# Rescheduling of the per-tile MoE routing on the vector engine between the router jobs and the shared-expert jobs

A Trainium2 kernel in raw Bass, reviewed for correctness before it was run.

## The reference

~~~python
import jax
import jax.numpy as jnp
from jax import lax
import numpy as np
D_MODEL = 1024
BATCH = 1
SEQ = 512
DEPTH = 2
GRID_W = 64
CTX_LEN = 256
NORM_EPS = 1e-6
ROPE_BASE = 10000.0
N_MOD = 6
MLA_HEADS = 8
MLA_Q_LORA = 384
MLA_KV_LORA = 256
MLA_NOPE = 64
MLA_ROPE = 32
MLA_V = 64
MLA_WIDTH = MLA_HEADS * MLA_V
MLA_SCALE = (MLA_NOPE + MLA_ROPE) ** -0.5
ATTN_Q_BLOCK = 128
POOL_WINDOWS = (2, 4, 8, 16)
POOL_GROUPS = 4
POOL_GROUP_DIM = 128
POOL_WIDTH = POOL_GROUPS * POOL_GROUP_DIM
SWA_Q_HEADS = 8
SWA_KV_HEADS = 2
SWA_HEAD_DIM = 64
SWA_WINDOW = 128
SWA_BLOCK = 128
SWA_WIDTH = SWA_Q_HEADS * SWA_HEAD_DIM
SWA_SCALE = SWA_HEAD_DIM ** -0.5
N_BRANCHES = 3
IN_SPLITS = (MLA_Q_LORA, MLA_KV_LORA, MLA_ROPE, POOL_WIDTH, SWA_Q_HEADS * SWA_HEAD_DIM, SWA_KV_HEADS * SWA_HEAD_DIM, SWA_KV_HEADS * SWA_HEAD_DIM, N_BRANCHES * D_MODEL)
IN_OFFSETS = tuple(sum(IN_SPLITS[:j]) for j in range(len(IN_SPLITS) + 1))
IN_WIDTH = IN_OFFSETS[-1]
N_EXPERTS = 64
TOP_K = 8
N_GROUPS = 8
TOPK_GROUPS = 4
EXPERTS_PER_GROUP = N_EXPERTS // N_GROUPS
D_EXPERT = 256
D_SHARED = 256
ROUTED_SCALE = 2.5
MOE_BLOCK = 128
kernel_name = "hybrid_mla_pool_swa_moe_dit"
def rmsnorm(x, g):
    xf = x.astype(jnp.float32)
    y = xf * lax.rsqrt(jnp.mean(xf * xf, axis=-1, keepdims=True) + NORM_EPS)
    return (y * g.astype(jnp.float32)).astype(x.dtype)
def axial_rope_tables(n_tokens, rot_dim):
    rows = n_tokens // GRID_W
    t = jnp.arange(rows * GRID_W)
    row = (t // GRID_W).astype(jnp.float32)
    col = (t % GRID_W).astype(jnp.float32)
    n_freq = rot_dim // 4
    inv_freq = ROPE_BASE ** (-jnp.arange(n_freq, dtype=jnp.float32) / n_freq)
    ang_r = row[:, None] * inv_freq[None, :]
    ang_c = col[:, None] * inv_freq[None, :]
    return (jnp.cos(ang_r), jnp.sin(ang_r), jnp.cos(ang_c), jnp.sin(ang_c))
def apply_axial_rope(x, tabs):
    cos_r, sin_r, cos_c, sin_c = (t[None, :, None, :].astype(x.dtype) for t in tabs)
    r1, r2, c1, c2 = jnp.split(x, 4, axis=-1)
    return jnp.concatenate([r1 * cos_r - r2 * sin_r, r2 * cos_r + r1 * sin_r,
                            c1 * cos_c - c2 * sin_c, c2 * cos_c + c1 * sin_c], axis=-1)
def in_proj(h, w_in, first, last):
    y = h @ w_in[:, IN_OFFSETS[first]:IN_OFFSETS[last]]
    cuts = [IN_OFFSETS[j] - IN_OFFSETS[first] for j in range(first + 1, last)]
    return jnp.split(y, cuts, axis=-1)
def mla_queries(cq, g_q, w_uq):
    B, L, _ = cq.shape
    q = (rmsnorm(cq, g_q) @ w_uq).reshape(B, L, MLA_HEADS, MLA_NOPE + MLA_ROPE)
    return q[..., :MLA_NOPE], q[..., MLA_NOPE:]
def mla_keys(ckv, g_kv, w_ukv):
    B, L, _ = ckv.shape
    kv = (rmsnorm(ckv, g_kv) @ w_ukv).reshape(B, L, MLA_HEADS, MLA_NOPE + MLA_V)
    return kv[..., :MLA_NOPE], kv[..., MLA_NOPE:]
def mla_attend(q_nope, q_rope, k_nope, k_rope, v):
    s = jnp.einsum('bqhd,bkhd->bhqk', q_nope, k_nope) + jnp.einsum('bqhd,bkd->bhqk', q_rope, k_rope)
    p = jax.nn.softmax(s.astype(jnp.float32) * MLA_SCALE, axis=-1).astype(v.dtype)
    return jnp.einsum('bhqk,bkhd->bqhd', p, v)
def mla_latent_attention(q_nope, q_rope, k_nope, k_rope, v, ck_nope, ck_rope, cv):
    B, S = q_nope.shape[:2]
    nb = S // ATTN_Q_BLOCK
    kn = jnp.concatenate([ck_nope, k_nope], axis=1)
    kr = jnp.concatenate([ck_rope, k_rope], axis=1)
    vv = jnp.concatenate([cv, v], axis=1)
    def to_blocks(t):
        return jnp.moveaxis(t.reshape((B, nb, ATTN_Q_BLOCK) + t.shape[2:]), 1, 0)
    out = lax.map(lambda qb: mla_attend(qb[0], qb[1], kn, kr, vv), (to_blocks(q_nope), to_blocks(q_rope)))
    return jnp.moveaxis(out, 0, 1).reshape(B, S, MLA_WIDTH)
def multiscale_pool(u, w_pool, pool_scale):
    B, L, _ = u.shape
    uf = u.astype(jnp.float32)
    cs = jnp.pad(jnp.cumsum(uf, axis=1), ((0, 0), (1, 0), (0, 0)))
    t = jnp.arange(L)
    outs = []
    for j, w in enumerate(POOL_WINDOWS):
        lo = jnp.clip(t - w // 2, 0, L)
        hi = jnp.clip(t + w - w // 2, 0, L)
        cnt = (hi - lo).astype(jnp.float32)[None, :, None]
        sl = slice(j * POOL_GROUP_DIM, (j + 1) * POOL_GROUP_DIM)
        cs_g = cs[:, :, sl]
        outs.append((cs_g[:, hi] - cs_g[:, lo]) / cnt - uf[:, :, sl])
    pooled = jnp.concatenate(outs, axis=-1).astype(u.dtype).reshape(B, L, POOL_GROUPS, POOL_GROUP_DIM)
    mixed = jnp.einsum('blgc,gcd->blgd', pooled, w_pool).reshape(B, L, POOL_WIDTH)
    return mixed * pool_scale
def swa_latent_attention(q, k, v, kc, vc, sink):
    B, S = q.shape[:2]
    G = SWA_Q_HEADS // SWA_KV_HEADS
    nb = S // SWA_BLOCK
    qb = q.reshape(B, nb, SWA_BLOCK, SWA_KV_HEADS, G, SWA_HEAD_DIM)
    def band(t):
        tp = jnp.pad(t, ((0, 0), (SWA_BLOCK, SWA_BLOCK), (0, 0), (0, 0)))
        tp = tp.reshape(B, nb + 2, SWA_BLOCK, SWA_KV_HEADS, SWA_HEAD_DIM)
        return jnp.concatenate([tp[:, :-2], tp[:, 1:-1], tp[:, 2:]], axis=2)
    kb, vb = band(k), band(v)
    blk = jnp.arange(nb)[:, None, None]
    qpos = blk * SWA_BLOCK + jnp.arange(SWA_BLOCK)[None, :, None]
    kpos = (blk - 1) * SWA_BLOCK + jnp.arange(3 * SWA_BLOCK)[None, None, :]
    mask = (jnp.abs(qpos - kpos) <= SWA_WINDOW) & (kpos >= 0) & (kpos < S)
    s_band = jnp.einsum('bnqhgd,bnkhd->bnhgqk', qb, kb).astype(jnp.float32) * SWA_SCALE
    s_band = jnp.where(mask[None, :, None, None], s_band, -jnp.inf)
    s_ctx = jnp.einsum('bnqhgd,bchd->bnhgqc', qb, kc).astype(jnp.float32) * SWA_SCALE
    s_sink = jnp.broadcast_to(sink.astype(jnp.float32).reshape(1, 1, SWA_KV_HEADS, G, 1, 1), s_band.shape[:-1] + (1,))
    p = jax.nn.softmax(jnp.concatenate([s_band, s_ctx, s_sink], axis=-1), axis=-1).astype(v.dtype)
    n_band = 3 * SWA_BLOCK
    n_ctx = kc.shape[1]
    out = (jnp.einsum('bnhgqk,bnkhd->bnqhgd', p[..., :n_band], vb)
           + jnp.einsum('bnhgqc,bchd->bnqhgd', p[..., n_band:n_band + n_ctx], vc))
    return out.reshape(B, S, SWA_WIDTH)
def swa_context_attention(q, k, v, sink):
    B, C = q.shape[:2]
    G = SWA_Q_HEADS // SWA_KV_HEADS
    qg = q.reshape(B, C, SWA_KV_HEADS, G, SWA_HEAD_DIM)
    s = jnp.einsum('bqhgd,bkhd->bhgqk', qg, k).astype(jnp.float32) * SWA_SCALE
    s_sink = jnp.broadcast_to(sink.astype(jnp.float32).reshape(1, SWA_KV_HEADS, G, 1, 1), s.shape[:-1] + (1,))
    p = jax.nn.softmax(jnp.concatenate([s, s_sink], axis=-1), axis=-1)[..., :-1].astype(v.dtype)
    return jnp.einsum('bhgqk,bkhd->bqhgd', p, v).reshape(B, C, SWA_WIDTH)
def merge_branches(gate_logits, y_mla, y_pool, y_swa, w_br_mla, w_br_pool, w_br_swa, w_out):
    g_mla, g_pool, g_swa = jnp.split(jax.nn.sigmoid(gate_logits), N_BRANCHES, axis=-1)
    merged = g_mla * (y_mla @ w_br_mla) + g_pool * (y_pool @ w_br_pool) + g_swa * (y_swa @ w_br_swa)
    return merged @ w_out
def token_mixers(h_lat, h_ctx, ctx_out, w_in, g_mla_q, g_mla_kv, w_mla_uq, w_mla_ukv, w_pool, pool_scale,
                 swa_sink, w_br_mla, w_br_pool, w_br_swa, w_out, rope_mla, rope_swa):
    B, S, _ = h_lat.shape
    C = h_ctx.shape[1]
    cq, ckv, kr, u, qs, ks, vs, gl = in_proj(h_lat, w_in, 0, 8)
    q_nope, q_rope = mla_queries(cq, g_mla_q, w_mla_uq)
    k_nope, v_mla = mla_keys(ckv, g_mla_kv, w_mla_ukv)
    q_rope = apply_axial_rope(q_rope, rope_mla)
    k_rope = apply_axial_rope(kr[:, :, None, :], rope_mla)[:, :, 0, :]
    qs = apply_axial_rope(qs.reshape(B, S, SWA_Q_HEADS, SWA_HEAD_DIM), rope_swa)
    ks = apply_axial_rope(ks.reshape(B, S, SWA_KV_HEADS, SWA_HEAD_DIM), rope_swa)
    vs = vs.reshape(B, S, SWA_KV_HEADS, SWA_HEAD_DIM)
    if ctx_out:
        ccq, cckv, ckr, cu, cqs, cks, cvs, cgl = in_proj(h_ctx, w_in, 0, 8)
    else:
        cckv, ckr = in_proj(h_ctx, w_in, 1, 3)
        cks, cvs = in_proj(h_ctx, w_in, 5, 7)
    ck_nope, cv_mla = mla_keys(cckv, g_mla_kv, w_mla_ukv)
    cks = cks.reshape(B, C, SWA_KV_HEADS, SWA_HEAD_DIM)
    cvs = cvs.reshape(B, C, SWA_KV_HEADS, SWA_HEAD_DIM)
    y_mla = mla_latent_attention(q_nope, q_rope, k_nope, k_rope, v_mla, ck_nope, ckr, cv_mla)
    y_pool = multiscale_pool(u, w_pool, pool_scale)
    y_swa = swa_latent_attention(qs, ks, vs, cks, cvs, swa_sink)
    y_lat = merge_branches(gl, y_mla, y_pool, y_swa, w_br_mla, w_br_pool, w_br_swa, w_out)
    if not ctx_out:
        return y_lat, None
    cq_nope, cq_rope = mla_queries(ccq, g_mla_q, w_mla_uq)
    cy_mla = mla_attend(cq_nope, cq_rope, ck_nope, ckr, cv_mla).reshape(B, C, MLA_WIDTH)
    cy_pool = multiscale_pool(cu, w_pool, pool_scale)
    cy_swa = swa_context_attention(cqs.reshape(B, C, SWA_Q_HEADS, SWA_HEAD_DIM), cks, cvs, swa_sink)
    y_ctx = merge_branches(cgl, cy_mla, cy_pool, cy_swa, w_br_mla, w_br_pool, w_br_swa, w_out)
    return y_lat, y_ctx
def moe_ffn(h, w_router, router_bias, w_eg, w_eu, w_ed, w_sg, w_su, w_sd):
    T, D = h.shape
    scores = jax.nn.sigmoid((h @ w_router).astype(jnp.float32))
    sel = scores + router_bias.astype(jnp.float32)
    grp_score = lax.top_k(sel.reshape(T, N_GROUPS, EXPERTS_PER_GROUP), 2)[0].sum(-1)
    grp_idx = lax.top_k(grp_score, TOPK_GROUPS)[1]
    grp_mask = jnp.any(grp_idx[:, :, None] == jnp.arange(N_GROUPS)[None, None, :], axis=1)
    sel = jnp.where(jnp.repeat(grp_mask, EXPERTS_PER_GROUP, axis=1), sel, -jnp.inf)
    idx = lax.top_k(sel, TOP_K)[1]
    wts = jnp.take_along_axis(scores, idx, axis=1)
    wts = wts / jnp.sum(wts, axis=-1, keepdims=True) * ROUTED_SCALE
    A = T * TOP_K
    flat_e = idx.reshape(-1)
    flat_w = wts.reshape(-1)
    order = jnp.argsort(flat_e)
    sorted_e = flat_e[order]
    counts = jnp.bincount(flat_e, length=N_EXPERTS)
    padded = (counts + MOE_BLOCK - 1) // MOE_BLOCK * MOE_BLOCK
    pad_end = jnp.cumsum(padded)
    pad_start = pad_end - padded
    start = jnp.cumsum(counts) - counts
    dest = pad_start[sorted_e] + jnp.arange(A) - start[sorted_e]
    n_rows = -(-(A + N_EXPERTS * (MOE_BLOCK - 1)) // MOE_BLOCK) * MOE_BLOCK
    n_blocks = n_rows // MOE_BLOCK
    row_tok = jnp.full((n_rows,), T, jnp.int32).at[dest].set((order // TOP_K).astype(jnp.int32))
    row_w = jnp.zeros((n_rows,), h.dtype).at[dest].set(flat_w[order].astype(h.dtype))
    block_e = jnp.minimum(jnp.searchsorted(pad_end, jnp.arange(n_blocks) * MOE_BLOCK, side='right'), N_EXPERTS - 1)
    h_pad = jnp.concatenate([h, jnp.zeros((1, D), h.dtype)], axis=0)
    def expert_block(args):
        tok, e = args
        xb = h_pad[tok]
        return (jax.nn.silu(xb @ w_eg[e]) * (xb @ w_eu[e])) @ w_ed[e]
    y = lax.map(expert_block, (row_tok.reshape(n_blocks, MOE_BLOCK), block_e)).reshape(n_rows, D)
    routed = jnp.zeros((T + 1, D), h.dtype).at[row_tok].add(y * row_w[:, None])[:T]
    shared = (jax.nn.silu(h @ w_sg) * (h @ w_su)) @ w_sd
    return routed + shared
def setup_inputs(seed: int = 0) -> dict:
    key = jax.random.key(seed)
    ks = jax.random.split(key, 32)
    f32 = jnp.float32
    def nrm(k, shape, scale):
        return jax.random.normal(k, shape, f32) * scale
    L = DEPTH
    return {
        "x": nrm(ks[0], (BATCH, SEQ, D_MODEL), 1.0),
        "c": nrm(ks[1], (BATCH, D_MODEL), 1.0),
        "ctx": nrm(ks[2], (BATCH, CTX_LEN, D_MODEL), 1.0),
        "c_ctx": nrm(ks[3], (D_MODEL,), 1.0),
        "w_mod": nrm(ks[4], (L, D_MODEL, N_MOD * D_MODEL), 0.5 * D_MODEL ** -0.5),
        "b_mod": nrm(ks[5], (L, N_MOD * D_MODEL), 0.02),
        "g_mix": 1.0 + nrm(ks[6], (L, D_MODEL), 0.05),
        "g_ffn": 1.0 + nrm(ks[7], (L, D_MODEL), 0.05),
        "w_in": nrm(ks[8], (L, D_MODEL, IN_WIDTH), D_MODEL ** -0.5),
        "g_mla_q": 1.0 + nrm(ks[9], (L, MLA_Q_LORA), 0.05),
        "g_mla_kv": 1.0 + nrm(ks[10], (L, MLA_KV_LORA), 0.05),
        "w_mla_uq": nrm(ks[11], (L, MLA_Q_LORA, MLA_HEADS * (MLA_NOPE + MLA_ROPE)), MLA_Q_LORA ** -0.5),
        "w_mla_ukv": nrm(ks[12], (L, MLA_KV_LORA, MLA_HEADS * (MLA_NOPE + MLA_V)), MLA_KV_LORA ** -0.5),
        "w_pool": nrm(ks[13], (L, POOL_GROUPS, POOL_GROUP_DIM, POOL_GROUP_DIM), POOL_GROUP_DIM ** -0.5),
        "pool_scale": 1.0 + nrm(ks[14], (L, POOL_WIDTH), 0.1),
        "swa_sink": nrm(ks[15], (L, SWA_Q_HEADS), 0.5),
        "w_br_mla": nrm(ks[16], (L, MLA_WIDTH, D_MODEL), MLA_WIDTH ** -0.5),
        "w_br_pool": nrm(ks[17], (L, POOL_WIDTH, D_MODEL), POOL_WIDTH ** -0.5),
        "w_br_swa": nrm(ks[18], (L, SWA_WIDTH, D_MODEL), SWA_WIDTH ** -0.5),
        "w_out": nrm(ks[19], (L, D_MODEL, D_MODEL), D_MODEL ** -0.5),
        "w_router": nrm(ks[20], (L, D_MODEL, N_EXPERTS), D_MODEL ** -0.5),
        "router_bias": nrm(ks[21], (L, N_EXPERTS), 0.01),
        "w_exp_gate": nrm(ks[22], (L, N_EXPERTS, D_MODEL, D_EXPERT), D_MODEL ** -0.5),
        "w_exp_up": nrm(ks[23], (L, N_EXPERTS, D_MODEL, D_EXPERT), D_MODEL ** -0.5),
        "w_exp_down": nrm(ks[24], (L, N_EXPERTS, D_EXPERT, D_MODEL), D_EXPERT ** -0.5),
        "w_sh_gate": nrm(ks[25], (L, D_MODEL, D_SHARED), D_MODEL ** -0.5),
        "w_sh_up": nrm(ks[26], (L, D_MODEL, D_SHARED), D_MODEL ** -0.5),
        "w_sh_down": nrm(ks[27], (L, D_SHARED, D_MODEL), D_SHARED ** -0.5),
        "g_final": 1.0 + nrm(ks[28], (D_MODEL,), 0.05),
    }
def reference(x, c, ctx, c_ctx, w_mod, b_mod, g_mix, g_ffn, w_in, g_mla_q, g_mla_kv, w_mla_uq, w_mla_ukv,
              w_pool, pool_scale, swa_sink, w_br_mla, w_br_pool, w_br_swa, w_out, w_router, router_bias,
              w_exp_gate, w_exp_up, w_exp_down, w_sh_gate, w_sh_up, w_sh_down, g_final):
    B, S, D = x.shape
    C = ctx.shape[1]
    rope_mla = axial_rope_tables(S, MLA_ROPE)
    rope_swa = axial_rope_tables(S, SWA_HEAD_DIM)
    xc = ctx
    for i in range(DEPTH):
        last = i == DEPTH - 1
        mod_lat = (jax.nn.silu(c) @ w_mod[i] + b_mod[i])[:, None, :]
        mod_ctx = (jax.nn.silu(c_ctx) @ w_mod[i] + b_mod[i])[None, None, :]
        sh1, sc1, gt1, sh2, sc2, gt2 = jnp.split(mod_lat, N_MOD, axis=-1)
        csh1, csc1, cgt1, csh2, csc2, cgt2 = jnp.split(mod_ctx, N_MOD, axis=-1)
        h_lat = rmsnorm(x, g_mix[i]) * (1 + sc1) + sh1
        h_ctx = rmsnorm(xc, g_mix[i]) * (1 + csc1) + csh1
        y_lat, y_ctx = token_mixers(h_lat, h_ctx, not last, w_in[i], g_mla_q[i], g_mla_kv[i], w_mla_uq[i],
                                    w_mla_ukv[i], w_pool[i], pool_scale[i], swa_sink[i], w_br_mla[i],
                                    w_br_pool[i], w_br_swa[i], w_out[i], rope_mla, rope_swa)
        x = x + gt1 * y_lat
        f_lat = (rmsnorm(x, g_ffn[i]) * (1 + sc2) + sh2).reshape(B * S, D)
        moe_args = (w_router[i], router_bias[i], w_exp_gate[i], w_exp_up[i], w_exp_down[i],
                    w_sh_gate[i], w_sh_up[i], w_sh_down[i])
        if last:
            x = x + gt2 * moe_ffn(f_lat, *moe_args).reshape(B, S, D)
        else:
            xc = xc + cgt1 * y_ctx
            f_ctx = (rmsnorm(xc, g_ffn[i]) * (1 + csc2) + csh2).reshape(B * C, D)
            f_out = moe_ffn(jnp.concatenate([f_lat, f_ctx], axis=0), *moe_args)
            x = x + gt2 * f_out[:B * S].reshape(B, S, D)
            xc = xc + cgt2 * f_out[B * S:].reshape(B, C, D)
    return rmsnorm(x, g_final)
_drawn_inputs = setup_inputs
def setup_inputs(seed=0):
    import zlib
    import numpy as np
    out = dict(_drawn_inputs(seed))
    spreads = {}
    factors = {'g_mla_q': 8.0, 'g_mla_kv': 3.198, 'swa_sink': 24.019}
    for name, (base, spread) in spreads.items():
        noise = np.random.default_rng([zlib.crc32(name.encode()), seed]).standard_normal(out[name].shape)
        drawn = base * np.exp(spread * noise) if base else spread * noise
        out[name] = jnp.asarray(drawn.astype(out[name].dtype))
    for name, factor in factors.items():
        out[name] = (out[name] * factor).astype(out[name].dtype)
    return out
~~~

## The kernel before

This version passed the check below.

Parts that the change does not touch are left out, as marked.

~~~python
from contextlib import ExitStack
import concourse.bass as bass
from concourse import mybir
F32, BF16, I32 = mybir.dt.float32, mybir.dt.bfloat16, mybir.dt.int32
ALU, ACT, AX = mybir.AluOpType, mybir.ActivationFunctionType, mybir.AxisListType
P = 128
D, DEPTH, SEQ, CTX = 1024, 2, 512, 256
DK = D // P
TOK = CTX + SEQ
NT, CT = TOK // P, CTX // P
EPS = 1e-6
QL, KVL, ROPE, POOLW, SWQ, SWKV = 384, 256, 32, 512, 512, 128
OFF_CQ, OFF_CKV, OFF_U, OFF_QS, OFF_KS, OFF_G = 0, 384, 672, 1184, 1696, 1952
HEADS, NOPE, VD, HD = 8, 64, 64, 64
MLA_SCALE, SWA_SCALE = (NOPE + ROPE) ** -0.5, HD ** -0.5
E, DE, TOPK, GROUPS, KEEP = 64, 256, 8, 8, 4
ROUTED = 2.5
NEG = -1e30
UW = 800
UC, UL = 8, 8 + CTX + 16
MAXB = TOK // P
TABN = 120
UNROLL = 4
HROW = D + E
RING, SLOT = 3, 4096
NVEC = 73
V_B, V_GM, V_GF, V_PS, V_GQ, V_GKV = 0, 48, 56, 64, 68, 71
CONSTS = {}
# ... lines 29 to 34 left out
NCONST = _at
# ... lines 36 to 38 left out
def max_blocks(l):
    return (len(active(l)) * P * TOPK + E * (P - 1)) // P
def max_turns(l):
    return -(-max_blocks(l) // UNROLL) * UNROLL
# ... lines 43 to 45 left out
def make_plan():
# ... lines 47 to 75 left out
    def attention(l, br):
        items = [(t, h) for t in active(l) for h in range(HEADS)]
        late = []
        add("S", l, br, 0, drain="act" if br == "m" else "dve")
        for i in range(len(items) + 2):
            if l == 0 and br == "s" and i in (16, 32):
                more_modulation()
            if i + 1 < len(items):
                add("S", l, br, i + 1, drain="act" if br == "m" else "dve")
            if i < len(items):
                add("T", l, br, i, drain="act" if i % 2 else "dve")
            for t in late:
                add("yT", l, br, t, drain="act")
            late = []
            if 1 <= i <= len(items):
                add("PV", l, br, i - 1)
                if items[i - 1][1] == HEADS - 1:
# ... lines 93 to 99 left out
    for l in range(DEPTH):
        A = active(l)
# ... lines 102 to 155 left out
        for i, t in enumerate(A):
            if i == len(A) - 1:
                for u in A:
                    add("pos", l, u, drain="dve")
# ... lines 160 to 168 left out
def build(nc, x, c, ctx, c_ctx, w_mod, b_mod, g_mix, g_ffn, w_in, g_mla_q, g_mla_kv, w_mla_uq, w_mla_ukv, w_pool,
          pool_scale, swa_sink, w_br_mla, w_br_pool, w_br_swa, w_out, w_router, router_bias, w_exp_gate, w_exp_up,
          w_exp_down, w_sh_gate, w_sh_up, w_sh_down, g_final, consts, mask, rope_mla, rope_swa, out):
    H = nc.dram_tensor("h_rows", [TOK + P, HROW], F32, kind="Internal").ap()
    ACC = [nc.dram_tensor(f"acc{i}", [TOK + P, D], F32, kind="Internal").ap() for i in range(2)]
    XS = nc.dram_tensor("x_saved", [TOK, D], F32, kind="Internal").ap()
    jobs, names, panels = make_plan()
    panel_no = {p[0]: n for n, p in enumerate(panels)}
    with ExitStack() as stack:
        def sb(name, n, dt=F32, rows=P):
            return stack.enter_context(nc.sbuf_tensor(name, [rows, n], dt))
        def sem(name):
            return stack.enter_context(nc.semaphore(name))
        XA = sb("region_x", 6144)
        HT = sb("region_h", 6144)
        Q = sb("region_q", 6144)
        K = sb("region_k", 6144)
        VY = sb("region_v", 6144)
        C = sb("region_c", 4608)
# ... lines 188 to 199 left out
        AB = sb("AB", DEPTH * 32)
# ... lines 201 to 218 left out
        XT = XA[:].rearrange("p (t d) -> p t d", t=NT)
# ... lines 220 to 225 left out
        XN = Q[:].rearrange("p (t d) -> p t d", t=NT)
# ... lines 227 to 230 left out
        QT = Q[:].rearrange("p (h n) -> p h n", h=HEADS)
        KT = K[:].rearrange("p (h n) -> p h n", h=HEADS)
        V = VY[:, 0:3072].rearrange("p (t n) -> p t n", t=NT)
# ... lines 234 to 238 left out
        Y = {"m": Ym, "s": Ys}
# ... lines 240 to 242 left out
        QS = Q[:, 0:3072].rearrange("p (c n) -> p c n", c=4)
        KK = Q[:, 3072:4608].rearrange("p (c n) -> p c n", c=2)
        VS = Q[:, 4608:5376].rearrange("p (t n) -> p t n", t=NT)
        KS = Q[:, 5376:6144]
        U = K[:, 0:4 * UW].rearrange("p (c n) -> p c n", c=4)
        UT = K[:, 4 * UW:6 * UW].rearrange("p (c n) -> p c n", c=2)
        MG = K[:].rearrange("p (k n) -> p k n", k=DK)
        SG = C[:, 0:1536].rearrange("p (a n) -> p a n", a=2)
        mtmp = C[:, 1536:3072].rearrange("p (a n) -> p a n", a=2)
        BC = {("A2", 0): Q[:, 0:1024], ("A2", 1): Q[:, 1024:2048], ("B2", 0): Q[:, 2048:3072],
# ... lines 253 to 266 left out
        WSL = [K, VY]
# ... lines 268 to 270 left out
        PS = stack.enter_context(nc.psum_tensor("ps", [P, 4096], F32))
        slot = [PS[:, 1024 * i:1024 * i + 1024] for i in range(3)]
        OB = [PS[:, 3072:3584], PS[:, 3584:4096]]
# ... lines 274 to 298 left out
        L = [{n: sem(f"{n}_{l}") for n in ("wgu0", "wgu1", "wdn0", "wdn1", "gu_done", "tr_done", "hT_done", "idx_done",
# ... lines 300 to 329 left out
        def tile_no(l, br, t):
            return (2 * NT if l else 0) + (len(active(l)) if br == "s" else 0) + active(l).index(t)
        def column(l, which, s, k):
            if which in ("A1", "A2"):
# ... lines 334 to 337 left out
        def norm_no(l, i):
            return [0, 1 + NT, 2 + NT + len(active(1))][l] + i + 1
        def roped_no(l, what):
            return 8 * l + {"k": 1, 0: 2, 1: 3, "s": 8}[what]
# ... lines 342 to 355 left out
        def _(sp):
# ... lines 357 to 421 left out
            for l in range(DEPTH):
                A = active(l)
# ... lines 424 to 470 left out
                for i, t in enumerate(A):
                    g = i + (len(active(0)) if l else 0)
                    if i >= 2:
                        sp.wait_ge(combined, g - 1)
# ... lines 475 to 480 left out
                else:
                    for i, t in enumerate(A):
                        sp.wait_ge(fin_ready, i + 1)
                        sp.dma_start(out[0, (t - CT) * P:(t - CT + 1) * P, :], XT[:, t, :]).then_inc(s_out, 16)
                    sp.wait_ge(s_out, 16 * len(A))
        @block.tensor
        def _(pe):
# ... lines 488 to 496 left out
            def project(ps, weight, src, everything, rows=P):
                pieces = [(0, 0, TOK // 2), (512, TOK // 2, TOK // 2)] if everything else [(0, CTX, SEQ)]
                for at, tok, n in pieces:
                    for k in range(len(weight)):
                        last = mm(ps[0:rows, at:at + n], weight[k], src[k][:, tok:tok + n],
                                  start=k == 0, stop=k == len(weight) - 1)
                return last
            def turn(ps, tiles):
# ... lines 505 to 508 left out
            def moe(l, part):
# ... lines 510 to 512 left out
                A = active(l)
                def slots_of(n, count):
                    pe.wait_ge(sl["oh_ready"], count)
                    for i, t in enumerate(A):
                        last = mm(m_i, oh[:, n % 2, t, :], tokb[:, 3 * t:3 * t + 3], start=i == 0, stop=i == len(A) - 1)
                    last.then_inc(sl["idx_done"], 1)
                def turn_tokens(s, gathered):
# ... lines 520 to 567 left out
            for job in jobs:
                kind, a = job.kind, job.args
                if job.drain:
                    ps = slot[job.slot]
                    if len(fills) >= 3:
                        pe.wait_ge(drained[fills[-3].drain], fills[-3].count)
                    fills.append(job)
# ... lines 575 to 595 left out
                elif kind in ("cq", "ckv", "kr", "qs", "ks"):
                    l = a[0]
                    col, width, key = {"cq": (0, 384, "cq"), "ckv": (0, 288, "ckv"), "kr": (256, 288, "ckv"),
                                       "qs": (0, 512, "qs"), "ks": (0, 256, "ks")}[kind]
                    col += P * a[1] if len(a) > 1 else 0
                    w = chunks(panel((key, l)), DK, width)
                    rows = ROPE if kind == "kr" else P
# ... lines 603 to 659 left out
                elif kind == "T":
# ... lines 661 to 663 left out
                    else:
                        pe.wait_ge(exp_ready, exp_no(l, i))
                    n = len(key_tiles(l, br, i))
                    last = turn(ps, [(j * P, Pb[:, i % 2, j * P:j * P + P]) for j in range(n)])
                elif kind == "PV":
# ... lines 669 to 675 left out
                    for j, kt in enumerate(ks):
                        v = V[:, kt, VD * h:VD * h + VD] if br == "m" else VS[:, kt, HD * (h // 4):HD * (h // 4) + HD]
                        last = mm(OB[g % 2][:, VD * h:VD * h + VD], PTb[:, i % 2, j * P:j * P + P], v,
                                  start=j == 0, stop=j == len(ks) - 1)
                    if h == HEADS - 1:
                        last.then_inc(o_full, 1)
# ... lines 682 to 698 left out
                elif kind in ("u", "pm"):
# ... lines 700 to 708 left out
                    for col, n in ((0, SEQ), (512, CTX))[:2 if l < DEPTH - 1 else 1]:
                        for k in range(len(ws)):
                            last = mm(ps[:, col:col + n], ws[k], xs[k][:, at[col]:at[col] + n],
                                      start=k == 0, stop=k == len(ws) - 1)
                elif kind in ("g", "b"):
                    l, n2, b, cc = a
# ... lines 715 to 773 left out
                elif kind == "pos":
                    l, t = a
                    A = active(l)
# ... lines 777 to 779 left out
                elif kind == "cnt":
                    A = active(a[0])
# ... lines 782 to 801 left out
        def _(act):
            A_ = nc.scalar.activation
# ... lines 804 to 830 left out
            for job in jobs:
# ... lines 832 to 915 left out
                elif kind == "T" and mine:
                    n = P * len(key_tiles(l, a[1], a[2]))
                    last = copy(PTb[:, a[2] % 2, 0:n], ps[:, 0:n])
                elif kind == "yT":
# ... lines 920 to 983 left out
        def _(dve):
# ... lines 985 to 994 left out
            def inv_mean(out_, in_, n):
                link(ts(out_, in_, 1.0 / n, EPS, ALU.mult, ALU.add))
                return vec.reciprocal(out_, out_)
            def route(l, t):
                sc = scores[:, t * E:t * E + E]
                sel, t1, t2, t3 = (rt[:, i * E:i * E + E] for i in range(4))
# ... lines 1001 to 1033 left out
            def moe(l, part):
                sl = L[l]
                A = active(l)
                a0 = A[0]
                n_blocks = dve.value_load(tab[0:1, 2 * TABN:2 * TABN + 1], min_val=1, max_val=max_blocks(l))
                def one_hot(n, s):
                    e = dve.value_load(tab[0:1, bass.ds(n, 1)], min_val=0, max_val=E - 1)
                    b = dve.value_load(tab[0:1, bass.ds(n + TABN, 1)], min_val=0, max_val=MAXB - 1)
                    a, _ = CONSTS["slot1"]
                    slots = con[:, bass.ds(a + b * P, P)].unsqueeze(1).broadcast_to([P, len(A), P])
                    rows = posm[:, a0 * E:NT * E].rearrange("p (t e) -> p t e", e=E)[:, :, bass.ds(e, 1)]
                    tt(oh[:, s, a0:NT, :], slots, rows.broadcast_to([P, len(A), P]), ALU.is_equal)\
                        .then_inc(sl["oh_ready"], 1)
                    return e
# ... lines 1048 to 1098 left out
            def combine(l):
                A = active(l)
# ... lines 1101 to 1109 left out
                    dve.wait_ge(s_gfin, 16)
                    for i, t in enumerate(A):
                        dve.wait_ge(ssq_ready, norm_no(l + 1, i))
                        inv_mean(ssq[:, t:t + 1], ssq[:, t:t + 1], D).then_inc(var_ready, 1)
                        dve.wait_ge(rstd_ready, norm_no(l + 1, i))
                        stt(XT[:, t, :], XT[:, t, :], rstd[:, t:t + 1], BC["A2", 0], ALU.mult, ALU.mult)\
                            .then_inc(fin_ready, 1)
            vec.memset(cT[:], 0.0).then_inc(cT_zero, 1)
            dve.wait_ge(s_con, 16)
            vec.tensor_copy(onesb[:], cst("ones"))
            vec.tensor_copy(trib[:], cst("tri"))
            vec.tensor_copy(tokb[:], cst("tokid"))
            dve.wait_ge(s_mask, 16)
            dve.wait_ge(sink_neg, 1)
            vec.tensor_copy(masks[:], K[:, 0:MASK + MASK2])
            vec.memset(zero[:], 0.0).then_inc(s_zero, 1)
            for job in jobs:
                kind, a, ps = job.kind, job.args, slot[job.slot] if job.drain else None
                mine = job.drain == "dve"
                l = a[0] if a else 0
                last = None
                if (kind, a) in (("mod", (0, 0)), ("h", (1, 0))):
                    dve.wait_ge(ssq_ready, norm_no(l, 0))
                    inv_mean(ssq[:, 0:NT], ssq[:, 0:NT], D).then_inc(var_ready, 1)
                    dve.wait_ge(rstd_ready, norm_no(l, 0))
                    for t in range(NT):
                        ts(XN[:, t, :], XT[:, t, :], rstd[:, t:t + 1], None, ALU.mult).then_inc(xn_ready, 1)
                if mine:
                    dve.wait_ge(filled, job.fill)
                if kind == "vec":
                    last = vec.tensor_copy(vecT[:, l * NVEC:l * NVEC + NVEC], ps[:, 0:NVEC])
                elif kind == "mod":
                    if a[1] == 0:
                        after(dve, "vec", l)
                    at = l * 96 + 8 * a[1]
                    b4 = vecT[:, l * NVEC + V_B + 4 * a[1]:l * NVEC + V_B + 4 * a[1] + 4]
                    last = tt(modT[:, at:at + 8].rearrange("p (j s) -> p j s", s=2),
                              ps[:, 0:8].rearrange("p (j s) -> p j s", s=2), b4.unsqueeze(2).broadcast_to([P, 4, 2]), ALU.add)
                    if a[1] in (3, 11):
                        last.then_inc(drained["dve"], 1)
                        last = None
                        dve.wait_ge(drained["dve"], job.count)
                        i, g, m = (0, V_GM, 1) if a[1] == 3 else (1, V_GF, 4)
                        gain = vecT[:, l * NVEC + g:l * NVEC + g + DK].unsqueeze(2).broadcast_to([P, DK, 2])
                        ins = stt(AB[:, l * 32 + 16 * i:l * 32 + 16 * i + 16].rearrange("p (k s) -> p k s", s=2),
                                  modT[:, l * 96 + 16 * m:l * 96 + 16 * m + 16].rearrange("p (k s) -> p k s", s=2),
                                  1.0, gain, ALU.add, ALU.mult)
                        ins.then_inc(setup_dve, 1)
                elif kind == "h" and mine:
                    k = a[1]
                    if k == 1:
                        dve.wait_ge(setup_dve, 2 * l + 1)
                    for at, tok, n, s in ((0, CTX, SEQ, 0), (512, 0, CTX, 1)):
                        last = ts(hT[:, k, tok:tok + n], ps[:, at:at + n], column(l, "A1", s, k), column(l, "sh1", s, k),
                                  ALU.mult, ALU.add)
                elif kind in ("rq", "rk"):
                    i = int(kind == "rk")
                    ev = full(l, kind) or bool(i)
                    v = sview(rb[:, i, :], ev)
                    ts(v, pview(ps, ev), 1.0 / (KVL if i else QL), EPS, ALU.mult, ALU.add).then_inc(drained["dve"], 1)
                    dve.wait_ge(drained["dve"], job.count)
                    vec.reciprocal(v, v).then_inc(rms_rec, 1)
                    dve.wait_ge(rms_sqrt, 2 * l + 2 - i)
                    n, buf, g0 = (2, ckvT, V_GKV) if i else (3, cqT, V_GQ)
                    for k in range(n):
                        y = sview(buf[:, k, :], ev)
                        ins = stt(y, y, vecT[:, l * NVEC + g0 + k:l * NVEC + g0 + k + 1], v, ALU.mult, ALU.mult)
                    ins.then_inc(cn_ready, 1)
                elif kind == "krp":
                    dve.wait_ge(s_csm, 16 * (l + 1))
                    rotate(kr, ps, cs_m, 32).then_inc(roped, 1)
                    dve.wait_ge(roped, roped_no(l, "k"))
                elif kind == "qrp":
                    rotate(qr[:, a[1], :], ps, cs_m).then_inc(roped, 1)
                    dve.wait_ge(roped, roped_no(l, a[1]))
                elif kind in ("qsp", "ksp"):
                    if kind == "qsp" and a[1] == 0:
                        dve.wait_ge(s_css, 16 * (l + 1))
                    rotate(QS[:, a[1], :] if kind == "qsp" else KS, ps, cs_s).then_inc(roped, 1)
                    dve.wait_ge(roped, 8 * l + (4 + a[1] if kind == "qsp" else 8))
                elif kind in ("qn", "kn") and mine:
                    T_, ev = (QT, full(l, kind)) if kind == "qn" else (KT, True)
                    for hh in range(2):
                        last = ts(sview(T_[0:64, 2 * a[1] + hh, :], ev), pview(ps[64 * hh:64 * hh + 64, :], ev, 64),
                                  -MLA_SCALE if kind == "qn" else 1.0, None, ALU.mult)
                elif kind == "v" and mine:
                    last = vec.tensor_copy(V[:, a[1], :], ps[:, 0:512])
                elif kind == "S":
                    _, br, i = a
                    t, h, at, parts = attn(l, br, i)
                    w = sum(n for _, _, n in parts)
                    g = tile_no(l, br, t)
                    dve.wait_ge(filled, job.fill)
                    b1 = nb[:, 8 * (g % 2) + h:8 * (g % 2) + h + 1]
                    if br == "m":
                        vec.tensor_reduce(b1, ps[:, 0:w], AX.X, ALU.min).then_inc(max_ready, 1)
                    else:
                        if t < CT:
                            band = masks[:, MASK - CTX:MASK]
                        elif t == NT - 1:
                            band = masks[:, MASK:MASK + MASK2]
                        else:
                            band = masks[:, MASK - w:MASK]
                        ns = sink[:, (2 * l + 1) * HEADS + h:(2 * l + 1) * HEADS + h + 1]
                        vec.tensor_tensor_reduce(Pb[:, i % 2, 0:w], ps[:, at:at + w], band, 1.0, ns, ALU.add, ALU.min,
                                                 b1).then_inc(drained["dve"], 1)
                        if h == HEADS - 1:
                            dve.wait_ge(drained["dve"], job.count)
                            tt(nb[:, 16 + 8 * (g % 2):24 + 8 * (g % 2)], nb[:, 8 * (g % 2):8 * (g % 2) + 8],
                               sink[:, 2 * l * HEADS:(2 * l + 1) * HEADS], ALU.add).then_inc(sink_sum, 1)
                elif kind == "T" and mine:
                    n = P * len(key_tiles(l, a[1], a[2]))
                    last = vec.tensor_copy(PTb[:, a[2] % 2, 0:n], ps[:, 0:n])
                elif kind == "PV" and a[2] % HEADS == HEADS - 1:
                    _, br, i = a
                    t = attn(l, br, i)[0]
                    g = tile_no(l, br, t)
                    dve.wait_ge(o_full, g + 1)
                    d8, r8 = den[:, 8 * (g % 2):8 * (g % 2) + 8], rden[:, 8 * (g % 2):8 * (g % 2) + 8]
                    if br == "s":
                        dve.wait_ge(sink_exp, sink_no(l, t))
                        link(tt(d8, d8, nb[:, 16 + 8 * (g % 2):24 + 8 * (g % 2)], ALU.add))
                    link(vec.reciprocal(r8, d8))
                    tt(ytok[:, g % 2, :].rearrange("p (h n) -> p h n", h=HEADS), OB[g % 2].rearrange("p (h n) -> p h n", h=HEADS),
                       r8.unsqueeze(2).broadcast_to([P, HEADS, VD]), ALU.mult).then_inc(o_drained, 1)
                elif kind == "pm":
                    g = a[1]
                    sc = vecT[:, l * NVEC + V_PS + g:l * NVEC + V_PS + g + 1]
                    last = ts(Yp[:, g, CTX:TOK], ps[:, 0:SEQ], sc, None, ALU.mult)
                    if l < DEPTH - 1:
                        last = ts(Yp[:, g, 0:CTX], ps[:, 512:512 + CTX], sc, None, ALU.mult)
                elif kind == "b":
                    _, n2, b, cc = a
                    i = gate_no(n2, b, cc)
                    after(dve, "g", *a)
                    ev = full(l, kind)
                    gate, mrow = sview(SG[:, i % 2, :], ev), sview(MG[:, 2 * n2 + cc, :], ev)
                    if b == 0:
                        last = tt(mrow, gate, pview(ps, ev), ALU.mult)
                    else:
                        tmp = sview(mtmp[:, i % 2, :], ev)
                        link(tt(tmp, gate, pview(ps, ev), ALU.mult))
                        last = tt(mrow, mrow, tmp, ALU.add)
                elif kind == "o":
                    t = a[1]
                    n = active(l).index(t)
                    s = 0 if t >= CT else 1
                    if n == 0:
                        dve.wait_ge(s_xr, 32 if l == 0 else 48)
                        for which in ("gt1", "A2", "B2"):
                            after(dve, "bc", l, which, 0)
                            if l < DEPTH - 1:
                                after(dve, "bc", l, which, 1)
                    link(tt(otmp, ps, BC["gt1", s], ALU.mult))
                    tt(XT[:, t, :], XT[:, t, :], otmp, ALU.add).then_inc(drained["dve"], 1)
                    dve.wait_ge(ssq_ready, norm_no(l, n + 1))
                    inv_mean(ssq[:, t:t + 1], ssq[:, t:t + 1], D).then_inc(var_ready, 1)
                    dve.wait_ge(rstd_ready, norm_no(l, n + 1))
                    if n >= 2:
                        after(dve, "f", l, active(l)[n - 2])
                        dve.wait_ge(s_h[n % 2], store_no(l, n) - 16)
                    fr = fb[:, n % 2, :]
                    link(stt(fr, XT[:, t, :], rstd[:, t:t + 1], BC["A2", s], ALU.mult, ALU.mult))
                    tt(fr, fr, BC["B2", s], ALU.add).then_inc(f_ready, 1)
                elif kind == "r":
                    pass
                elif kind == "sg":
                    n = active(l).index(a[1])
                    dve.wait_ge(sh_silu, n + 1 + (NT if l else 0))
                    last = tt(hb[:, n % 2, :], s1[:, n % 2, :], ps[:, DE:2 * DE], ALU.mult)
                    last.then_inc(drained["dve"], 1)
                    last = None
                    if n < len(active(l)) - 3:
                        route(l, a[1])
                    elif n == len(active(l)) - 3:
                        for t in active(l)[-3:]:
                            route(l, t)
                elif kind == "pos":
                    t = a[1]
                    last = tt(posm[:, t * E:t * E + E], ps[:, 0:E], Mb[:, t * E:t * E + E], ALU.mult)
                elif kind == "cnt":
                    link(vec.tensor_copy(endc[0:E, 0:1], ps[0:E, 0:1]))
                    link(ts(endc[0:E, 1:1 + MAXB], cst("thr", E), endc[0:E, 0:1], None, ALU.is_lt))
                    link(vec.tensor_reduce(endc[0:E, 8:9], endc[0:E, 1:1 + MAXB], AX.X, ALU.add))
                    last = vec.tensor_copy(nbb[0:E, 0:1], endc[0:E, 8:9])
                elif kind == "end":
                    link(vec.tensor_copy(endc[0:E, 9:10], ps[0:E, 0:1]))
                    last = ts(Gb[0:E, :], cst("iotan", E), endc[0:E, 9:10], None, ALU.is_ge)
                elif kind == "tab":
                    ts(tabf[0:1, 0:TABN], ps[0:1, 0:TABN], float(E - 1), None, ALU.min)
                    link(tt(tabf[0:1, TABN:2 * TABN], cst("iotan", 1), ps[0:1, 128:128 + TABN], ALU.subtract))
                    ts(tabf[0:1, TABN:2 * TABN], tabf[0:1, TABN:2 * TABN], float(MAXB - 1), None, ALU.min)
                    link(vec.tensor_copy(tabf[0:1, 2 * TABN:2 * TABN + 1], ps[0:1, 256:257]))
                    last = vec.tensor_copy(tab[0:1, 0:2 * TABN + 1], tabf[0:1, 0:2 * TABN + 1])
                    last.then_inc(drained["dve"], 1)
                    last = None
                    dve.wait_ge(drained["dve"], job.count)
                    dve.sem_inc(tab_ready, 1)
                elif kind == "moe":
                    moe(l, "turns")
                    loop_end(dve)
                    combine(l)
                elif kind == "first":
                    moe(l, "first")
                if last is not None:
                    last.then_inc(drained["dve"], 1)
                elif kind in ("krp", "qrp", "qsp", "ksp"):
                    dve.sem_inc(drained["dve"], 1)
        @block.gpsimd
        def _(pool):
            gp = nc.gpsimd
            turns = s_turns
            def link(ins):
                step("pool", pool, ins)
            for l in range(DEPTH):
                pool.dma_start(bias[:, l * E:l * E + E], router_bias[l].partition_broadcast(P)).then_inc(s_row, 16)
                pool.dma_start(sink[:, 2 * l * HEADS:(2 * l + 1) * HEADS], swa_sink[l].partition_broadcast(P)).then_inc(s_row, 16)
            pool.wait_ge(s_con, 16)
            pool.wait_ge(s_row, 32 * DEPTH)
            for l in range(DEPTH):
                ins = gp.tensor_scalar(sink[:, (2 * l + 1) * HEADS:(2 * l + 2) * HEADS],
                                       sink[:, 2 * l * HEADS:(2 * l + 1) * HEADS], -1.0, None, ALU.mult)
            ins.then_inc(sink_neg, 1)
            pool.wait_ge(s_zero, 1)
            zr = zero[:].unsqueeze(1).broadcast_to([P, 4, 256])
            pool.dma_start(H[TOK:TOK + P, 0:D].rearrange("p (a n) -> p a n", a=4), zr).then_inc(s_hz, 16)
            pool.dma_start(H[TOK:TOK + P, D:HROW], zero[:, 0:E]).then_inc(s_hz, 16)
            pool.wait_ge(s_hz, 32)
            for l in range(DEPTH):
                A, sl = active(l), L[l]
                pool.wait_ge(filled, names["yT", l, "m", NT - 1].fill)
                gp.memset(K[:, 0:4 * UW], 0.0).then_inc(u_zero, 1)
                pool.wait_ge(u_zero, l + 1)
                lo, hi = (0, UW) if l < DEPTH - 1 else (UL - 8, UW)
                for g in range(4):
                    after(pool, "u", l, g)
                    u, bufs = U[:, g, :], [UT[:, 0, :], UT[:, 1, :]]
                    link(gp.tensor_tensor(bufs[0][:, lo + 1:hi], u[:, lo:hi - 1], u[:, lo + 1:hi], ALU.add))
                    src, a, b = 0, lo + 1, hi
                    for d in (1, 2, 4)[:g]:
                        a, b = a + d, b - d
                        link(gp.tensor_tensor(bufs[1 - src][:, a:b], bufs[src][:, a - d:b - d], bufs[src][:, a + d:b + d], ALU.add))
                        src = 1 - src
                    w = bufs[src]
                    link(gp.tensor_scalar(w[:, a:b], w[:, a:b], 1.0 / (2 << g), None, ALU.mult))
                    e0 = CONSTS["edges"][0] + 16 * g
                    edge = con[:, e0:e0 + 16].rearrange("p (a n) -> p a n", a=2)
                    for start, n in ((UL, SEQ), (UC, CTX))[:2 if l < DEPTH - 1 else 1]:
                        for side in range(2):
                            v = w[:, start + side * (n - 8):start + side * (n - 8) + 8]
                            ins = gp.tensor_tensor(v, v, edge[:, side, :], ALU.mult)
                        link(ins)
                    for start, n in ((UL, SEQ), (UC, CTX))[:2 if l < DEPTH - 1 else 1]:
                        ins = gp.tensor_tensor(u[:, start:start + n], w[:, start:start + n], u[:, start:start + n], ALU.subtract)
                    ins.then_inc(pooled, 1)
                    pool.wait_ge(pooled, 4 * l + g + 1)
                for n, t in enumerate(A):
                    pool.wait_ge(f_ready, n + 1 + (NT if l else 0))
                    pool.dma_start(H[t * P:t * P + P, 0:D], fb[:, n % 2, :]).then_inc(s_h[n % 2], 16)
                    pool.dma_start(ACC[1][t * P:t * P + P, :].rearrange("p (a n) -> p a n", a=4), zr).then_inc(s_acc1, 16)
                for n, t in enumerate(A):
                    pool.wait_ge(w_ready, n + 1 + (NT if l else 0))
                    pool.dma_start(H[t * P:t * P + P, D:HROW], Wt[:, n % 2, :]).then_inc(s_w[n % 2], 16)
                    if n < len(A) - 2:
                        after(pool, "sd", l, t)
                        pool.dma_start(ACC[0][t * P:t * P + P, :], yb[:, n % 2, :]).then_inc(s_sh[n % 2], 16)
                for s in range(2):
                    for q in (s_h, s_w):
                        pool.wait_ge(q[s], store_no(l, len(A) - 2 + s))
                def gather(s, i4, count):
                    pool.wait_ge(sl["idx_ready"], count)
                    pool.sem_inc(turns, 1)
                    pool.indirect_dma_start(xg[:, s, :], None, H, bass.IndirectOffsetOnAxis(ap=idx[:, i4:i4 + 1], axis=0))\
                        .then_inc(sl[f"gat{s}"], 16)
                def add_block(s, i4, k, before):
                    pool.wait_ge(sl["y_a"], k + 2)
                    pool.wait_ge(sl["y_b"], k + 2)
                    pool.wait_ge(sl[f"scat{s}"], 16 * (before + 1))
                    pool.sem_inc(turns, 1)
                    pool.indirect_dma_start(ACC[s], bass.IndirectOffsetOnAxis(ap=idx[:, i4:i4 + 1], axis=0),
                                            yb[:, s, :], None, compute_op=ALU.add).then_inc(sl[f"scat{s}"], 16)
                for s in range(2):
                    gather(s, s, s + 1)
                for n in (len(A) - 2, len(A) - 1):
                    after(pool, "sd", l, A[n])
                    pool.dma_start(ACC[0][A[n] * P:A[n] * P + P, :], yb[:, n % 2, :]).then_inc(s_sh[n % 2], 16)
                for s in range(2):
                    pool.wait_ge(s_sh[s], store_no(l, len(A) - 2 + s))
                pool.wait_ge(s_acc1, 16 * (NT + (len(A) if l else 0)))
                for s in range(2):
                    pool.dma_start(ACC[s][TOK:TOK + P, :].rearrange("p (a n) -> p a n", a=4), zr).then_inc(sl[f"scat{s}"], 16)
                pool.wait_ge(tab_ready, l + 1)
                n_blocks = pool.value_load(tab[0:1, 2 * TABN:2 * TABN + 1], min_val=1, max_val=max_blocks(l))
                pool.wait_ge(sl["h_ready"], 1)
                gather(0, 2, 3)
                with pool.Fori(0, max_turns(l) // UNROLL) as m:
                    with pool.If(UNROLL * m < n_blocks):
                        for r in range(UNROLL):
                            n, s = UNROLL * m + r + 1, (r + 1) % 2
                            with pool.If(n < n_blocks):
                                pool.wait_ge(sl["h_ready"], n + 1)
                                gather(s, (r + 3) % 4, n + 3)
                            with pool.If(n <= n_blocks):
                                add_block(1 - s, r, n - 1, UNROLL // 2 * m + r // 2)
                pool.wait_ge(sl["scat0"], 16 * ((n_blocks + 1) // 2) + 16)
                pool.wait_ge(sl["scat1"], 16 * (n_blocks // 2) + 16)
                pool.wait_ge(sl["gat0"], 16 * ((n_blocks + 1) // 2) + 16)
                pool.wait_ge(sl["gat1"], 16 * (n_blocks // 2) + 16)
                pool.sem_inc(turns, 1)
                loop_end(pool)
def constants():
    import numpy as np
    con = np.zeros((P, NCONST), np.float32)
    def put(name, v):
        a, b = CONSTS[name]
        con[:, a:b] = v
    i = np.arange(P)
    put("ident", np.eye(P))
    put("ones", 1.0)
    put("perm16", (i[:, None] ^ 16) == i[None, :])
    put("perm8", (i[:, None] ^ 8) == i[None, :])
    put("tri", i[:, None] <= i[None, :])
    put("tokid", np.stack([np.stack([i, np.full(P, P * t), np.ones(P)], 1) for t in range(NT)], 1).reshape(P, -1))
    put("thr", P * np.arange(MAXB))
    put("sel2", i[:, None] % 32 == np.arange(2)[None, :])
    put("iotan", np.arange(TABN))
    put("dummy", (TOK + i)[:, None])
    put("negdummy", -(TOK + i)[:, None])
    edges = np.ones((4, 2, 8))
    for g in range(4):
        w = 2 << g
        for j in range(8):
            edges[g, 0, j] = w / (j + w // 2 - max(j - w // 2, 0))
            edges[g, 1, j] = w / (min(w // 2, 8 - j) + w // 2)
    put("edges", edges.reshape(1, -1))
    put("lower", (np.arange(8)[None, :] < np.arange(8)[:, None]).reshape(1, -1))
    put("slot1", 1 + np.arange(TOK))
    prev = np.where(i[None, :] >= i[:, None], 0.0, -NEG)
    nxt = np.where(i[None, :] <= i[:, None], 0.0, -NEG)
    mask = np.concatenate([prev, np.zeros((P, P)), nxt, np.zeros((P, CTX)), prev, np.zeros((P, 3 * P))], 1)
    def rope(dim):
        n = dim // 4
# ... lines 1452 to 1462 left out
_INS = ['x', 'c', 'ctx', 'c_ctx', 'w_mod', 'b_mod', 'g_mix', 'g_ffn', 'w_in', 'g_mla_q', 'g_mla_kv', 'w_mla_uq',
        'w_mla_ukv', 'w_pool', 'pool_scale', 'swa_sink', 'w_br_mla', 'w_br_pool', 'w_br_swa', 'w_out', 'w_router',
        'router_bias', 'w_exp_gate', 'w_exp_up', 'w_exp_down', 'w_sh_gate', 'w_sh_up', 'w_sh_down', 'g_final']
def kernel(**inputs):
# ... lines 1467 to 1471 left out
    for name, a in [(n, inputs[n]) for n in _INS] + list(constants().items()):
        a = np.ascontiguousarray(a)
        arrays[f"in_{name}"] = a
        args.append(nc.dram_tensor(f"in_{name}", a.shape, mybir.dt.from_np(a.dtype), kind="ExternalInput").ap())
    args.append(nc.dram_tensor("out_0", (1, SEQ, D), F32, kind="ExternalOutput").ap())
# ... lines 1477 to 1480 left out
~~~

## The change

The change moves the vector engine's top-k routing to an earlier point in its job stream. Tiles below `NT - 2` are routed when their own router job `r` comes up, and the last two tiles are routed just after the first two shared-expert jobs `sg`. The routing masks and weights should then be ready before the `pos`, `cnt` and `tab` jobs need them. This replaces the burst of three routes at the third-last `sg`.

~~~diff
--- before.py
+++ after.py
@@ -1271,20 +1271,18 @@
                     fr = fb[:, n % 2, :]
                     link(stt(fr, XT[:, t, :], rstd[:, t:t + 1], BC["A2", s], ALU.mult, ALU.mult))
                     tt(fr, fr, BC["B2", s], ALU.add).then_inc(f_ready, 1)
                 elif kind == "r":
-                    pass
+                    if a[1] < NT - 2:
+                        route(l, a[1])
                 elif kind == "sg":
                     n = active(l).index(a[1])
                     dve.wait_ge(sh_silu, n + 1 + (NT if l else 0))
                     last = tt(hb[:, n % 2, :], s1[:, n % 2, :], ps[:, DE:2 * DE], ALU.mult)
                     last.then_inc(drained["dve"], 1)
                     last = None
-                    if n < len(active(l)) - 3:
-                        route(l, a[1])
-                    elif n == len(active(l)) - 3:
-                        for t in active(l)[-3:]:
-                            route(l, t)
+                    if n < 2:
+                        route(l, NT - 2 + n)
                 elif kind == "pos":
                     t = a[1]
                     last = tt(posm[:, t * E:t * E + E], ps[:, 0:E], Mb[:, t * E:t * E + E], ALU.mult)
                 elif kind == "cnt":
~~~

## The check

The check is the build for the chip, then a run in the instruction-level simulator with its race detector on. The run must end, and the outputs must be finite and agree with the reference within bounds. The ways it can end:

A. it passes
B. a data race: two accesses to the same memory (SBUF, PSUM or DRAM) that nothing orders, a PSUM bank conflict among them
C. a semaphore race: a wait that different increments can meet, or an increment or clear that is not ordered with a wait and can change what the wait sees
D. deadlock or hang: instructions wait on each other for ever, whether the build finds the cycle, the simulator stops, or the run times out
E. NaN or inf turns up in an output or on the way
F. wrong values: finite, but they differ from the reference by more than the check allows
G. a read of memory that was never written or still holds another tile's data, or an access out of bounds
H. the build refuses the kernel: no space, an operand or instruction that the hardware rules do not allow, or a check of the builder such as low-precision accumulation
I. the chip stops the program with an error

## The review, before the run

`route` itself lies in left-out lines. Its waits therefore have to be inferred from the visible code and from the fact that the earlier version passed.

**Coverage and order of routes (safe).** With `NT = 6`, layer 0 routes tiles 0..3 in `r` and tiles 4, 5 in `sg` 0 and 1. Layer 1 routes tiles 2, 3 in `r` and tiles 4, 5 in `sg`. Each active tile is routed once and in ascending order. Pool's count `pool.wait_ge(w_ready, n + 1 + (NT if l else 0))` therefore still pairs store n with route n.

**Drain counts (safe).** `sg` still increments `drained["dve"]` right after writing `hb`, before any route. In the `r` branch `last` stays None, so no stray increment appears.

**Scores (probably safe).** At `r`, the vector engine needs the ACT result of that same job. PE fills in job order, so a wait for that drain can be met. If `route` took this order from its later position instead, there would be a race.

**`Wt`, the doubtful place.** Pool reads it as `Wt[:, n % 2, :]`, so there are two buffers. The writer of index n must wait until store n−2 has completed on `s_w[n % 2]`. Nothing else in the visible code orders the DMA read with the overwrite. Pool's own `s_w` waits come only after all the stores, and the old version passed the race detector. `fb` shows the same idiom: `dve.wait_ge(s_h[n % 2], store_no(l, n) - 16)`.

Pool's order decides when store n−2 can happen:

- The first loop waits for `f_ready` of every active tile before any `Wt` store. `f_ready` comes from the `o` jobs on the vector engine.
- In the second loop, after store n, `if n < len(A) - 2: after(pool, "sd", l, t)` holds Pool until the shared down projection of tile n has drained. So store 1 follows `sd` 0, store 2 follows `sd` 1, and store 3 follows `sd` 2.
- `sd` n needs `hb` of tile n, which the vector engine writes in `sg` n.

The old schedule fits this exactly. In layer 0 the burst sits at `sg` 3. Route 5 there needs store 3, hence `sd` 2, hence `sg` 2, which is already past.

New schedule, layer 0:

- Route 2, in `r`, needs store 0 and so all six `f_ready`. This hangs if that `r` precedes the last `o` in the plan.
- Route 3, in `r`, needs store 1, hence `sd` 0, hence `sg` 0. This hangs if that `r` precedes `sg` 0, as is likely.
- Route 4, placed in `sg` 0 by `route(l, NT - 2 + n)`, needs store 2, hence `sd` 1, hence `hb` of tile 1. That is written in `sg` 1, later in the same vector stream.

The last cycle does not depend on the hidden job order. DVE waits on `s_w[0]`, Pool waits on `sd` 1, PE and ACT wait on `hb`, and `hb` waits on DVE. Route 5 in `sg` 1 has the same fault: it needs store 3, `sd` 2 and `sg` 2.

Layer 1 has four tiles. Route index 2 in `sg` 0 needs only store 0. Index 3 in `sg` 1 needs store 1 and `sd` 0, whose `hb` was written earlier. That layer would run, but layer 0 comes first.

**Scratch.** `rt`, `scores` and `Mb` are now touched earlier. If one of them aliased a region that the `o` or `f` jobs still use, a race could show before the stall. Their placement is hidden, though nothing visible suggests an alias.

**Numerics, shapes, build.** The routing arithmetic and its operands are unchanged, so no new build refusal, NaN or wrong value is expected.

The place deserving the least trust is `route(l, NT - 2 + n)` in `sg`, together with the early `r` routes, against Pool's interleaved `Wt` and `sd` sequence with two `Wt` buffers.

Chances: A 6%, B 5%, C 1%, D 85%, E 0.5%, F 1%, G 0.5%, H 0.5%, I 0.5%.

Forecast: D.

## The result

The version deadlocked.

~~~text
DeadlockException: Deadlock detected!
simulate(): machine quiescent with 17 timeline(s) still parked — deadlock:
  core 0 I-10104: parked on SemWait { wait: SyncWait { sync_type: semaphore, id: 138, ant_name: Some("s_w1"), wait_mode: sem_ge_imm, wait_value: Some(16), wait_reg: None }, receive_overhead_ns: 7 }
  core 0 I-10106: parked on DeviceAcquire { device: Engine { engine: DVE, component: WAIT_STAGE }, role: OTHER, parts: DeviceParts { mask: 65535, mode: 0 } }
  core 0 I-12533: parked on SemWait { wait: SyncWait { sync_type: semaphore, id: 107, ant_name: Some("drained_act"), wait_mode: sem_ge_imm, wait_value: Some(208), wait_reg: None }, receive_overhead_ns: 8 }
  core 0 I-197: parked on SemWait { wait: SyncWait { sync_type: semaphore, id: 145, ant_name: Some("tab_ready"), wait_mode: sem_ge_imm, wait_value: Some(1), wait_reg: None }, receive_overhead_ns: 0 }
  core 0 I-4381: parked on DeviceAcquire { device: Engine { engine: PE, component: WAIT_STAGE }, role: OTHER, parts: DeviceParts { mask: 65535, mode: 0 } }
  core 0 I-4381: parked on SemWait { wait: SyncWait { sync_type: semaphore, id: 108, ant_name: Some("drained_dve"), wait_mode: sem_ge_imm, wait_value: Some(178), wait_reg: None }, receive_overhead_ns: 29 }
  core 0 I-4382: parked on DeviceAcquire { device: Engine { engine: PE, component: WAIT_STAGE }, role: OTHER, parts: DeviceParts { mask: 65535, mode: 0 } }
  core 0 I-4385: parked on DeviceAcquire { device: Engine { engine: PE, component: WAIT_STAGE }, role: OTHER, parts: DeviceParts { mask: 65535, mode: 0 } }
  core 0 I-8286: parked on SemWait { wait: SyncWait { sync_type: semaphore, id: 106, ant_name: Some("filled"), wait_mode: sem_ge_imm, wait_value: Some(385), wait_reg: None }, receive_overhead_ns: 8 }
  core 0 I-8288: parked on DeviceAcquire { device: Engine { engine: Activation, component: WAIT_STAGE }, role: OTHER, parts: DeviceParts { mask: 65535, mode: 0 } }
  core 0 I-8290: parked on DeviceAcquire { device: Engine { engine: Activation, component: WAIT_STAGE }, role: OTHER, parts: DeviceParts { mask: 65535, mode: 0 } }
  core 0 I-8292: parked on DeviceAcquire { device: Engine { engine: Activation, component: WAIT_STAGE }, role: OTHER, parts: DeviceParts { mask: 65535, mode: 0 } }
  core 0 I-8294: parked on DeviceAcquire { device: Engine { engine: Activation, component: WAIT_STAGE }, role: OTHER, parts: DeviceParts { mask: 65535, mode: 0 } }
  core 0 I-8296: parked on DeviceAcquire { device: Engine { engine: Activation, component: WAIT_STAGE }, role: OTHER, parts: DeviceParts { mask: 65535, mode: 0 } }
[cut]
~~~

## The repair

A later version passed the same check. Against the failing version:

~~~diff
--- before.py
+++ after.py
@@ -1362,21 +1362,21 @@
                     ins.then_inc(pooled, 1)
                     pool.wait_ge(pooled, 4 * l + g + 1)
                 for n, t in enumerate(A):
                     pool.wait_ge(f_ready, n + 1 + (NT if l else 0))
                     pool.dma_start(H[t * P:t * P + P, 0:D], fb[:, n % 2, :]).then_inc(s_h[n % 2], 16)
                     pool.dma_start(ACC[1][t * P:t * P + P, :].rearrange("p (a n) -> p a n", a=4), zr).then_inc(s_acc1, 16)
                 for n, t in enumerate(A):
                     pool.wait_ge(w_ready, n + 1 + (NT if l else 0))
                     pool.dma_start(H[t * P:t * P + P, D:HROW], Wt[:, n % 2, :]).then_inc(s_w[n % 2], 16)
-                    if n < len(A) - 2:
-                        after(pool, "sd", l, t)
-                        pool.dma_start(ACC[0][t * P:t * P + P, :], yb[:, n % 2, :]).then_inc(s_sh[n % 2], 16)
+                for n, t in enumerate(A[:-2]):
+                    after(pool, "sd", l, t)
+                    pool.dma_start(ACC[0][t * P:t * P + P, :], yb[:, n % 2, :]).then_inc(s_sh[n % 2], 16)
                 for s in range(2):
                     for q in (s_h, s_w):
                         pool.wait_ge(q[s], store_no(l, len(A) - 2 + s))
                 def gather(s, i4, count):
                     pool.wait_ge(sl["idx_ready"], count)
                     pool.sem_inc(turns, 1)
                     pool.indirect_dma_start(xg[:, s, :], None, H, bass.IndirectOffsetOnAxis(ap=idx[:, i4:i4 + 1], axis=0))\
                         .then_inc(sl[f"gat{s}"], 16)
                 def add_block(s, i4, k, before):
~~~

## Why

**The lines at fault.** The change moves `route` earlier on the vector engine (`if a[1] < NT - 2:` / `route(l, a[1])` under `r`). Pool still interleaves two jobs in one loop. After each store of `Wt[:, n % 2, :]` except those of the last two tiles it runs `after(pool, "sd", l, t)` before going on to the next tile. The vector engine needs Pool's later stores sooner than that loop can give them.

**Layer 0 in code order.** `NT = 6`, so the active tiles are 0 to 5 and index equals tile.

- Pool stores `Wt` for tile 0, then waits for `sd` of tile 0, then starts an `ACC[0]` store. Only then does it pass the `w_ready` wait and store `Wt` for tile 1.
- `Wt` has two halves, so routing tile 3 must reuse the half that store 1 reads. Its wait is in left-out lines, but the idiom is printed for `fb`: `dve.wait_ge(s_h[n % 2], store_no(l, n) - 16)`. For n = 3, with `s_w` in place of `s_h`, that gives store 1, `s_w[1]` at 16.
- The message shows this wait: I-10104 is parked on `s_w1`, wait_value 16. I-10106 is parked behind it for the DVE wait stage, so the waiter is on the vector engine.

**The holder.** Store 1 is behind `after(pool, "sd", l, t)` for tile 0. I-12533 waits for `drained_act` at 208 and has a higher number than the vector instructions shown. Pool's block is built last, so this fits Pool waiting for the drain of that `sd`. The printout does not name the engine.

**Closing the cycle.** A PE instruction, I-4381, waits for `drained_dve` at 178. I-8286, just ahead of the instructions queued for the Activation wait stage, waits for `filled` at 385. The vector engine is stopped inside a route, so it cannot raise `drained_dve`. PE cannot go on, `sd` of tile 0 does not drain, Pool does not issue store 1, and the vector wait is never met. I-197, on `tab_ready`, waits for a job further down the vector stream and is only a consequence.

**Why the earlier version ran.** Routes 0, 1 and 2 came in `sg` 0, 1 and 2, and routes 3, 4 and 5 in `sg` 3. Route 3 needed `sd` 0, route 4 needed `sd` 1 and route 5 needed `sd` 2. Each of these rests on an `hb` already written by an earlier `sg`.

**The repair.** It splits Pool's loop. The first loop now holds only the `w_ready` wait and the `Wt` store. `for n, t in enumerate(A[:-2]):` then does the `sd` waits and `ACC[0]` stores. Store n − 2 now depends on route n − 2 and, through this loop, no longer on any `sd` of its layer. This is a cure: the false ordering edge is gone, while the `Wt` wait and the `sd` wait before each plain `ACC[0]` store from `yb` remain. Every changed line takes part, and the slice covers the same tiles as the old condition `n < len(A) - 2`.

The repair makes the first `ACC[0]` store wait for all six routes. These end in `sg` 1, so `yb` should not yet need its third use. That part rests on hidden waits and on the later version passing.

**Not settled.** Which job count 178 belongs to is not shown. It may be `hb` of `sg` 0 or the slot reuse in `pe.wait_ge(drained[fills[-3].drain], fills[-3].count)`. The further cycles at routes 4 and 5 were not run, because the machine stopped earlier.

## On a chip

It would hang on a chip too, because the waits form a real cycle in the program. The Trainium skill's page "PSUM — Partial Sum Buffer" says that the VectorE queue is strict FIFO, so a later `sg` cannot pass a waiting route, and "Debugging Trainium Hangs" lists an unsatisfiable set of semaphore waits as a cause of hangs. No chip run is shown.

## The review in hindsight

The review was right, and its deciding step was to follow Pool's stream as well as the vector engine's: "store 1 follows `sd` 0, store 2 follows `sd` 1". It combined this with the two halves of `Wt`, inferring the hidden wait from the `fb` idiom. The message's `s_w1` at 16 confirms that wait.

Of its listed stops, the run met the second: "Route 3, in `r`, needs store 1, hence `sd` 0". The review rested its case mainly on route 4, which it could close without the plan's job order, and called the route 3 stop only likely. That was a sound way to argue, though the first stop came one route earlier.

Its first suspicion, that route 2 hangs if its `r` precedes the last `o`, did not happen. Read as Pool's, the `drained_act` wait lies past every `f_ready` wait. The repair left that loop alone and passed.

## What to carry to other kernels

When work moves earlier on one engine, list every buffer that it reuses and find what frees it. Then read the freeing engine's stream from its last completed step up to that release. Any unrelated wait in between becomes a dependency of the moved work, and if it rests on something later in the mover's own stream, the program stops. Putting independent stores in separate loops, as the repair did, can remove such an edge; check that each store keeps the wait it needs and that the new order, which delays the second loop, closes no cycle of its own.
